# A change to a kernel

A Trainium2 kernel in raw Bass. Each change is traced through the code before it is run; then its result is given, and at the end why.

## The inputs

From the reference program:

~~~python
D_MODEL = 1024
BATCH = 1
SEQ = 512
DEPTH = 2
HEAD_DIM = 64
MOBA_HEADS = 8
MOBA_BLOCK = 256
MOBA_TOPK = 3
MOBA_QCHUNK = 16
DIFF_HEADS = 4
DIFF_HEAD_DIM = 64
DIL_HEADS = 8
DIL_CONFIGS = ((128, 1), (512, 4), (2048, 16))
DIL_BLOCK = 128
MLA_HEADS = 4
MLA_Q_RANK = 256
MLA_KV_RANK = 128
MLA_NOPE_DIM = 128
MLA_ROPE_DIM = 64
MLA_V_DIM = 128
ROPE_THETA = 10000.0
Q_BLOCK = 128
REL_BUCKETS = 32
REL_MAX_DIST = 1024
N_BIAS_HEADS = MOBA_HEADS + DIFF_HEADS + DIL_HEADS
D_FF = 2816
CONV_WIDTH = 3
EPS = 1e-6
NEG = -1e30
N_EVEN = (DEPTH + 1) // 2
N_ODD = DEPTH // 2
MOBA_W = MOBA_HEADS * HEAD_DIM
DIFF_QK_W = DIFF_HEADS * 2 * DIFF_HEAD_DIM
DIFF_V_W = DIFF_HEADS * 2 * DIFF_HEAD_DIM
EVEN_IN_SPLIT = (MOBA_W, MOBA_W, MOBA_W, DIFF_QK_W, DIFF_QK_W, DIFF_V_W)
EVEN_IN = sum(EVEN_IN_SPLIT)
EVEN_MIX = MOBA_W + DIFF_V_W
DIL_W = DIL_HEADS * HEAD_DIM
ODD_IN_SPLIT = (DIL_W, DIL_W, DIL_W, MLA_Q_RANK, MLA_KV_RANK, MLA_ROPE_DIM)
ODD_IN = sum(ODD_IN_SPLIT)
def setup_inputs(seed=0):
    out = dict(first_inputs(seed))
    for name, value in second_inputs(seed + 1).items():
        if name != "x":
            out[name + "_2"] = value
    return out
def setup_inputs(seed=0):
    import zlib
    import numpy as np
    out = dict(_drawn_inputs(seed))
    spreads = {}
    factors = {'diff_lambda': 4.474,
     'diff_subln': 2.765,
     'odd_norm1': 7.144,
     'mla_q_norm': 8.0,
     'mla_kv_norm': 8.0,
     'ffn_conv_b': 3.023,
     'qk_norm_q_2': 7.352,
     'qk_norm_k_2': 6.979,
     'conv_b_2': 4.908}
    for name, (base, spread) in spreads.items():
        noise = np.random.default_rng([zlib.crc32(name.encode()), seed]).standard_normal(out[name].shape)
        drawn = base * np.exp(spread * noise) if base else spread * noise
        out[name] = __import__('jax').numpy.asarray(drawn.astype(out[name].dtype))
    for name, factor in factors.items():
        out[name] = (out[name] * factor).astype(out[name].dtype)
    return out
~~~

## The kernel

This version passes the check below. Parts that the changes do not touch are left out, as marked.

~~~python
from contextlib import ExitStack
import math
import numpy as np
import concourse.bass as bass
from concourse import mybir
F = mybir.dt.float32
FR = mybir.dt.float32r
ALU = mybir.AluOpType
ACT = mybir.ActivationFunctionType
S = 512
P = 128
DT = 8
# ... lines 13 to 44 left out
def counts(kind, seg=None, fin=0, mix=0):
# ... lines 46 to 53 left out
    elif kind in ("causal", "na", "diff"):
# ... lines 55 to 78 left out
    elif kind == "axial_kv":
        c.update(a=1, b=3, v=1, k=1, d=2 + TURN_LINKS, r=1)
    elif kind == "pool":
        c.update(a=1, pl=4)
    c["w"] = 1 if kind == "v" else 0
    return c
# ... lines 85 to 96 stand in the diff
    ("moba_q0", counts("q0", "moba_q0")), ("moba_v", counts("v", "moba_v", fin=1)), ("moba", counts("causal", "moba_qk")),
    ("diff_q0", counts("q0", "diff_q0")), ("diff_v", counts("v", "diff_v")), ("diff", counts("diff", "diff_qk")),
    ("out0", counts("out", "out0")),
    ("up0", counts("up1", "up0")), ("down0", counts("out", "down0")),
    ("mla_cq", counts("mla_cq", "mla_cq", fin=1)), ("norm_cq", counts("norm_small")), ("dil_v", counts("v", "dil_v")),
    ("mla_kv", counts("mla_kv", "mla_kv")), ("norm_ckv", counts("norm_small")), ("dil_q0", counts("q0", "dil_q0")),
    ("dil", counts("causal", "dil_qk")),
# ... lines 104 to 136 left out
def build(nc, x_in, weights, consts, cols_in, lam_in, rel_in, rpb_in, strips_rel, strips_na, out):
    with ExitStack() as ctx:
        def sb(name, shape, dt=F, stack=None):
            return (stack or ctx).enter_context(nc.sbuf_tensor(name, shape, dt))
        def sem(name):
            return ctx.enter_context(nc.semaphore(name))
# ... lines 143 to 154 left out
        region.close()
        region = ExitStack()
        yh = sb("yh", [P, 12, S], FR, region)
        yl = sb("yl", [P, 12, S], FR, region)
        inner = ExitStack()
        mh = sb("mh", [P, DT, S], FR, inner)
        ml = sb("ml", [P, DT, S], FR, inner)
# ... lines 162 to 171 stand in the diff
        y_tok = [sb(f"y_tok{i}", [P, QT, P], F, inner) for i in range(2)]
        strip = [sb(f"strip{i}", [P, STRIP], F, inner) for i in range(2)]
        inner.close()
        region.close()
        region = ExitStack()
        squares = sb("squares", [P, DT, S], F, region)
        region.close()
# ... lines 179 to 183 left out
        sb("under_band", [P, DT, S], F, region)
        band = sb("band", [P, 4, 3, BAND], F, region)
        region.close()
        fence = sb("fence", [P, 2 * FT * S])
        raw = [sb(f"raw{i}", [P, 1536]) for i in range(2)]
        wh = [sb(f"wh{i}", [P, 1536], FR) for i in range(2)]
        wl = [sb(f"wl{i}", [P, 1536], FR) for i in range(2)]
# ... lines 191 to 197 stand in the diff
        onesblk = sb("onesblk", [P, P])
        perm = [sb(f"perm{i}", [P, P]) for i in range(2)]
        rope = sb("rope", [P, 2, S])
# ... lines 201 to 218 left out
        onehot = strip[0][0:32, 0:640]
        negmask = strip[1][0:20, 0:640]
        ubias = sb("ubias", [P, 640])
# ... lines 222 to 227 stand in the diff
        raw_q, cosine_q, sine_q = (rotary[:, n, :] for n in range(3))
        maps = probs, late_maps
        turned_q, scaled_v, axial_key, axial_v = strip[0][:, 0:S], strip[1][:, 0:S], kr_sb, tmp[4]
        PA, PB, S0, S1, T0, T1, O0, O1 = (
            ctx.enter_context(nc.psum_tensor(n, [P, S], F))
            for n in ("PA", "PB", "S0", "S1", "T0", "T1", "O0", "O1"))
        SB, TB, OB = (S0, S1), (T0, T1), (O0, O1)
        POOL_U, POOL_Y = (S0, S1, T0, T1), (O0, O1, T0, T1)
        GATE, VALUE, GELU, PROD = S0, S1, T0, T1
        den_ready, den_copied, diff_ready = sem("den_ready"), sem("den_copied"), sem("diff_ready")
        const_in, table_in = sem("const_in"), sem("table_in")
        x_arrived = [sem(f"x_arrived{j}") for j in range(DT // 2)]
        skew_out = [sem(f"skew_out{i}") for i in range(3)]
        rope_in, rope_free = sem("rope_in"), sem("rope_free")
        raw_in = [sem("raw_in0"), sem("raw_in1")]
        w_head, w_split, entry_done = sem("w_head"), sem("w_split"), sem("entry_done")
        pa_taken, pb_taken = sem("pa_taken"), sem("pb_taken")
        s_ready, s_taken, p_ready = sem("s_ready"), sem("s_taken"), sem("p_ready")
        pt_ready, pt_copied = sem("pt_ready"), sem("pt_copied")
        o_ready, o_taken = sem("o_ready"), sem("o_taken")
        yt_ready, y_hi, y_split = sem("yt_ready"), sem("y_hi"), sem("y_split")
        strip_in = [[sem(f"strip_in{i}{s}") for s in range(2)] for i in range(2)]
        v_ready, v_copied, v_turned = sem("v_ready"), sem("v_copied"), sem("v_turned")
        sq_ready, acc_done, st_ready = sem("sq_ready"), sem("acc_done"), sem("st_ready")
        std_ready, rs_ready = sem("std_ready"), sem("rs_ready")
        inv_ready, spread_ready, xs_ready = sem("inv_ready"), sem("spread_ready"), sem("xs_ready")
        sum_ready, root_ready, token_ready = sem("sum_ready"), sem("root_ready"), sem("token_ready")
        sm_sq, sm_ss, sm_std, sm_f, sm_hi, sm_split = (
            sem(n) for n in ("sm_sq", "sm_ss", "sm_std", "sm_f", "sm_hi", "sm_split"))
        hh_ready, h_ready, x_post = sem("hh_ready"), sem("h_ready"), sem("x_post")
        gate_f = sem("gate_f")
        gelu_ready, act_f, act_hi, act_split = sem("gelu_ready"), sem("act_f"), sem("act_hi"), sem("act_split")
        m_f, m_hi, m_split, gate_ready, gate_done = sem("m_f"), sem("m_hi"), sem("m_split"), sem("gate_ready"), sem("gate_done")
        dvc = sem("dve_chain")
        yn_ss, yn_std, y_normed = sem("yn_ss"), sem("yn_std"), sem("y_normed")
        ax_sq, ax_ss, ax_n, ax_rot, ax_done = (sem(n) for n in ("ax_sq", "ax_ss", "ax_n", "ax_rot", "ax_done"))
# ... lines 264 to 269 stand in the diff
        lam_dot, lam_exp, u_ready, u_done = sem("lam_dot"), sem("lam_exp"), sem("u_ready"), sem("u_done")
        stored = sem("stored")
        block = ctx.enter_context(nc.Block())
        NTABLE, NFIRST = 7, 5
        def difference_bank(g):
            return (PA, PB, PB, O0)[g]
# ... lines 276 to 282 left out
        def _(sp):
# ... lines 284 to 296 left out
            def strips(name, i, layer, s, b):
                sp.wait_ge(s_taken, b["u"] + 2 + (0, 1, 8, 16)[i])
                at = strips_at[i % 2][s]
                if name == "na_qk":
                    head = layer * 8 + 2 * i + s
# ... lines 302 to 307 left out
                else:
                    head = {"moba_qk": 2 * i + s, "diff_qk": 8 + i, "dil_qk": 12 + 2 * i + s}[name]
# ... lines 310 to 393 left out
        def _(pe):
            mm = nc.tensor.matmul
# ... lines 396 to 521 left out
            def attention(b, b0, kind, last_parts=(), last_plan=()):
# ... lines 523 to 526 left out
                turns = Y_TURN[kind]
                end = turns[3]
                if kind == "axial":
                    parts = sum((q_parts(axial_turn(b, n)) for n in (1, 2, 3)), []) + list(last_parts)
                else:
                    parts = sum((qk_parts({**b, **{n: b[n] + m * g for n, m in (("e", 2), ("a", 1), ("b", 1))}},
# ... lines 533 to 539 stand in the diff
                    return S if full else (t // 2 % 4 + 1) * P
                def score(t):
                    g, head, qt = t // 8, t % 2, t // 2 % 4
                    if kind == "axial":
                        if t % 8 == 0:
                            pe.wait_ge(ax_done, b["r"] + g + 1)
                    elif t == 0:
                        pe.wait_ge(pa_taken, b0["a"] + 2)
                        pe.wait_ge(pb_taken, b0["b"] + 2)
                    elif t % 8 == 0:
                        pe.wait_ge(pa_taken, b["a"] + g + 1)
                        pe.wait_ge(pb_taken, b["b"] + g + 1)
# ... lines 552 to 557 stand in the diff
                       start=True, stop=True).then_inc(s_ready, 1)
                for t in range(end + 1):
                    if t < 32 and t % 2 == 0:
                        score(t); score(t + 1)
                    late = kind == "axial" and t in turns[0:2]
                    if t in turns and not late:
                        (y_turn if kind == "diff" else den_turn)(b, turns.index(t), kind)
# ... lines 565 to 575 left out
                    if 0 <= tt < 32:
# ... lines 577 to 580 left out
                        transposed(tt, span(tt)).then_inc(pt_ready, 1)
# ... lines 582 to 584 left out
                    if 0 <= tv < 32:
                        if tv == 0:
                            pe.wait_ge(y_split, 2 * b["g"] + 1)
                        g, head = tv // 8, tv % 2
# ... lines 589 to 616 left out
            def y_turn(b, g, kind):
                pe.wait_ge(y_normed, b["df"] + g + 1)
                if g == 0:
                    pe.wait_ge(pa_taken, b["a"] + 3 + 1)
# ... lines 621 to 626 left out
            def q_part(b, lo, hi):
                for k in range(lo, hi):
                    s = k // 4
                    if k == 0:
                        pe.wait_ge(pa_taken, b["a"] + 1)
# ... lines 632 to 642 left out
            def q_turn(b):
# ... lines 644 to 647 left out
                mm(PA[:, :], perm[1][:, :], turned_q, start=True, stop=True).then_inc(ax_rot, 1)
            def k_sum(bb, r_):
                pe.wait_ge(pb_taken, bb + 1)
                pe.wait_ge(ax_sq, r_ + 1)
                mm(PB[:, :], onesblk[:, :], tmp[3][:, :], start=True, stop=True).then_inc(ax_ss, 1)
# ... lines 653 to 978 left out
        def _(act):
            A = nc.scalar.activation
            def skew(dst, src, semaphore):
                act.dma_start(dst, src.rearrange("h (c n) -> h c n", c=1).to_broadcast(dst.shape)).then_inc(semaphore, 16)
            def root(b, copy=True):
# ... lines 984 to 986 left out
                if copy:
                    act.wait_ge(spread_ready, b["n"] + 1)
                    A(rs[:, :], O0[:, :], ACT.Copy).then_inc(rs_ready, 1)
            def sum_root(b):
                act.wait_ge(sum_ready, b["k"] + 1)
                A(acc[:, :], O1[:, :], ACT.Sqrt, scale=1.0 / 1024, bias=eps[:, 0:1]).then_inc(root_ready, 1)
            def renew(j, gain_at, buf):
                A(tile(hh, j), tile(x, j), ACT.Copy, scale=cols[:, bass.ds(gain_at + j, 1)]).then_inc(hh_ready, 1)
                A(buf, tile(x, j), ACT.Square).then_inc(sq_ready, 1)
            def renew_out(b, gain_at):
                with act.Fori(0, 4) as i:
                    for j, (bank, taken) in enumerate(((PA, pa_taken), (PB, pb_taken))):
                        n = 2 * i + j
                        act.wait_ge(xs_ready, b["xs"] + n + 1)
                        A(tile(hh, n), bank[:, :], ACT.Copy, scale=cols[:, bass.ds(gain_at + n, 1)]).then_inc(hh_ready, 1)
                        act.wait_ge(h_ready, b["h"] + n + 1)
                        act.wait_ge(acc_done, b["s"] + 2 * i + 1)
                        A(tmp[j][:, :], bank[:, :], ACT.Square).then_inc(sq_ready, 1)
                        A(tile(x, n), bank[:, :], ACT.Copy).then_inc(taken, 1)
            def square_out(b, e_per=1, of_x=False):
                with act.Fori(0, 4) as i:
                    for j, (bank, taken, key) in enumerate(((PA, pa_taken, "a"), (PB, pb_taken, "b"))):
# ... lines 1009 to 1013 left out
                        A(tmp[j][:, :], tile(x, 2 * i + j) if of_x else bank[:, :], ACT.Square).then_inc(sq_ready, 1)
# ... lines 1015 to 1018 left out
            def norm_small(src, n, D, at, dst):
                for j in range(n):
                    A(tmp[j % 2][:, :], src(j), ACT.Square).then_inc(sm_sq, 1)
                act.wait_ge(sm_ss, 1 if at == 0 else 2)
                A(tmp[2][:, :], O0[:, :], ACT.Sqrt, scale=1.0 / D, bias=eps[:, 0:1]).then_inc(sm_std, 1)
                for j in range(n):
                    act.wait_ge(sm_f, at + j + 1)
                    A(dst(j), tmp[3 + j % 2][:, :], ACT.Copy).then_inc(sm_hi, 1)
            def soften(u, t, L, free=None, to=probs):
                act.wait_ge(s_taken, u + t + 3)
# ... lines 1029 to 1034 stand in the diff
                A(probsT[t % 2][:, 0:L], TB[t % 2][:, 0:L], ACT.Copy).then_inc(pt_copied, 1)
            def attention(b, kind, ytile, early=None, gain=None, late={}):
                u, turns = b["u"], Y_TURN[kind]
                full = kind in ("na", "axial")
                scale = SUBG if kind == "diff" else 1.0
                act.wait_ge(o_taken, u + 2)
                for t in range(turns[3] + (2 if kind == "diff" else 4)):
                    if t == 4 and early is not None:
                        early()
                    if kind == "axial" and t < 24 and t % 8 == TURN["root"]:
                        q_root(axial_turn(b, t // 8 + 1)["r"])
                    if t < 32:
                        soften(u, t, S if full else (t // 2 % 4 + 1) * P,
                               (diff_ready, 4 * b["df"] + max(t // 2 - 1, 0)) if kind == "diff" else None,
# ... lines 1049 to 1054 stand in the diff
                        act.wait_ge(o_ready, u + 2 * n)
                        L = (n % 4 + 1) * P
                        A(probsT[n % 2][:, 0:L], TB[n % 2][:, 0:L], ACT.Copy).then_inc(pt_copied, 2)
                    tt = t - 2
                    if kind != "diff" and 0 <= tt < 32:
                        copy_turned(u, tt, S if full else (tt // 2 % 4 + 1) * P)
                    if kind == "axial" and t < 24:
# ... lines 1062 to 1071 left out
                    if kind == "diff" and t >= 15 and t % 8 == 7:
                        act.wait_ge(yn_ss, 4 * b["df"] + 4 * (t // 8))
                        A(rs4[:, 4:8], ss[:, 0:4], ACT.Sqrt, scale=1.0 / P, bias=eps[:, 0:1]).then_inc(yn_std, 1)
                    if kind == "diff" and t - 1 in turns:
                        g = turns.index(t - 1)
                        act.wait_ge(yt_ready, 2 * (b["g"] + g) + 3)
                        A(tile(yh, ytile + g), difference_bank(g)[:, :], ACT.Copy, scale=scale).then_inc(y_hi, 2)
                    if kind != "diff" and t - 1 in turns:
# ... lines 1080 to 1082 left out
                        A(flat_y(g), (PB if g < 3 else O0)[:, :], ACT.Copy).then_inc(den_copied, 1)
                    if kind != "diff" and t - 3 in turns:
                        g = turns.index(t - 3)
                        act.wait_ge(o_taken, u + 8 * g + 8 + 2)
                        A(tile(yh, ytile + g), flat_y(g), ACT.Copy).then_inc(y_hi, 2)
            def turn_square(taken, at):
                act.wait_ge(taken, at)
                A(tmp[3][:, :], tmp[2][:, :], ACT.Square).then_inc(ax_sq, 1)
            def q_square(at, gain):
                turn_square(pa_taken, at)
                A(turned_q, tmp[2][:, :], ACT.Copy, scale=gain).then_inc(ax_n, 1)
            def k_root(r_):
                act.wait_ge(ax_ss, r_ + 1)
                A(tmp[3][:, :], PB[:, :], ACT.Sqrt, scale=1.0 / 64, bias=eps[:, 0:1]).then_inc(pb_taken, 1)
            def q_root(r_):
                act.wait_ge(ax_ss, r_ + 1)
                A(rq_root, PB[:, 0:8], ACT.Sqrt, scale=1.0 / 64, bias=eps[:, 0:1]).then_inc(pb_taken, 1)
            def head_raw(h):
                act.wait_ge(qr_ready, h + 1)
                A(raw_q, PA[:, :], ACT.Copy).then_inc(qr_raw, 1)
            def head_query(h):
                act.wait_ge(qn_ready, h + 1)
                A(head_q[h % 2], PA[:, :], ACT.Copy, scale=-MLA_SCALE).then_inc(pa_taken, 1)
            def mla(b):
                u = b["u"]
                for t in range(20):
# ... lines 1109 to 1117 left out
                    if q == 3 and h >= 1:
                        act.wait_ge(yt_ready, 2 * (b["g"] + h - 1) + 3)
                        A(tile(yh, 4 + h - 1), head_bank(h - 1)[:, :], ACT.Copy).then_inc(y_hi, 2)
            def up(b, f):
                with act.Fori(0, FT) as i:
                    act.wait_ge(gate_f, b["z"] + i + 1)
                    A(GELU[:, :], tmp[0][:, :], f).then_inc(gelu_ready, 1)
                    act.wait_ge(act_f, b["z"] + i + 1)
                    A(tile(acth, i), PROD[:, :], ACT.Copy).then_inc(act_hi, 1)
            def merge(b, l):
                with act.Fori(0, 4) as i:
                    for q in range(6):
                        n = q % 3
                        act.wait_ge(pa_taken, b["a"] + 6 * i + q + 2)
                        act.wait_ge(pb_taken, b["b"] + 6 * i + q + 1)
                        bias = cols[:, bass.ds(CAT["b_gate"] + l * CPER + 8 * n + 2 * i + q // 3, 1)]
                        A(tmp[0][:, :], tmp[3][:, :], ACT.Sigmoid, bias=bias).then_inc(gate_done, 1)
                        if n == 2:
                            j = 2 * i + q // 3
                            act.wait_ge(m_f, b["m"] + j + 1)
                            A(tile(mh, j), tmp[1][:, :], ACT.Copy).then_inc(m_hi, 1)
# ... lines 1139 to 1153 left out
            for j in range(DT):
                act.wait_ge(x_arrived[j // 2], 16)
                A(hh[:, j, :], x[:, j, :], ACT.Copy, scale=cols[:, CAT["even_norm1"] + j:CAT["even_norm1"] + j + 1]
                  ).then_inc(hh_ready, 1)
            for j in range(DT):
                A(squares[:, j, :], x[:, j, :], ACT.Square).then_inc(sq_ready, 1)
            act.wait_ge(u_done, 1)
            skew(strips_rel[0:8], ubias[0:8, 0:640], skew_out[0])
# ... lines 1162 to 1167 stand in the diff
            sum_root(H("up0")); up(H("up0"), ACT.Gelu); renew_out(H("down0"), CAT["odd_norm1"])
            b = H("mla_cq")
            root(b)
            act.wait_ge(pb_taken, b["b"] + 2)
# ... lines 1172 to 1177 stand in the diff
            sum_root(H("up1")); up(H("up1"), ACT.Gelu); square_out(H("down1"), 2, True)
            b = H("norm_final")
            root(b, False); renew_norm(b, CAT["mix_pre"])
            with act.Fori(0, LAYERS2) as l:
                bk, b, ax = H("axial_kv", l), H("pool", l), H("axial", l)
# ... lines 1183 to 1187 left out
                for t, bank in enumerate(POOL_U):
# ... lines 1189 to 1192 left out
                    A(V[:, t, :], bank[:, :], ACT.Copy, scale=rsT[:, t:t + 1]).then_inc(u_copied, 1)
                gain = cols[:, bass.ds(CAT["gain_q"] + l * CPER, 1)]
                q_square(b["a"] + 2, gain)
                for g, bank in enumerate(POOL_U):
# ... lines 1197 to 1199 left out
                    A(yh[:, 4 + g, :], bank[:, :], ACT.Copy).then_inc(pool_hi, 1)
# ... lines 1201 to 1216 left out
        def _(dve):
            v = nc.vector
            TT, TS, STT = v.tensor_tensor, v.tensor_scalar, v.scalar_tensor_tensor
            chain = {"base": 0, "n": 0}
            def link(ins):
                ins.then_inc(dvc, 1)
# ... lines 1223 to 1231 left out
            def sum_factor(b):
                dve.wait_ge(root_ready, b["k"] + 1)
                v.reciprocal(rs[:, :], acc[:, :]).then_inc(dvc, 1)
            def sum_waited(b):
                dve.wait_ge(dvc, b["d"] + D0 + 1)
            def clear(b):
                v.memset(acc[:, :], 0.0).then_inc(acc_done, 1)
            def remainder(b, j, gain_at):
                dve.wait_ge(hh_ready, b["h"] + j + 1)
                STT(out=tile(hl, j), in0=tile(x, j), scalar=cols[:, bass.ds(gain_at + j, 1)],
                    in1=tile(hh, j).bitcast(F), op0=ALU.mult, op1=ALU.subtract).then_inc(h_ready, 1)
            def add_squares(b, j, buf):
                dve.wait_ge(sq_ready, b["q"] + j + 1)
                dve.wait_ge(acc_done, b["s"] + j + 1)
                TT(acc[:, :], acc[:, :], buf, ALU.add).then_inc(acc_done, 1)
# ... lines 1247 to 1266 left out
            def norm_post(b, gcol, gain_at):
# ... lines 1268 to 1270 left out
                def renew(j):
# ... lines 1272 to 1275 left out
                    TT(x[:, j, :], x[:, j, :], tmp[3 + j % 2][:, :], ALU.add).then_inc(x_post, 1)
                split_renewed(b, gain_at, renew)
            def norm_small(d, src, n, gcol, at, dst):
# ... lines 1279 to 1284 left out
                for j in range(n):
                    dve.wait_ge(sm_hi, at + j + 1)
                    TT(dst[1](j), tmp[3 + j % 2][:, :], dst[0](j).bitcast(F), ALU.subtract).then_inc(sm_split, 1)
                dve.wait_ge(sm_split, at + n)
            def v_copy(b):
                dve.wait_ge(o_ready, b["u"] + 2)
                for t in range(QT):
                    if t < QT - 1:
                        dve.wait_ge(v_ready, 3 * b["w"] + t + 1)
                    else:
                        dve.wait_ge(entry_done, b["e"] + 6)
                    TS(V[:, t, :], (S0, S1, T0, T1)[t][:, :], rsT[:, t:t + 1], None, ALU.mult).then_inc(v_copied, 1)
            def score(u, t, kind, L, bias):
                dve.wait_ge(s_ready, u + t + 2)
# ... lines 1299 to 1315 left out
            def y_divide(b, g):
                dve.wait_ge(o_ready, b["u"] + 8 * g + 8 + 2)
                dve.wait_ge(den_copied, b["dc"] + g + 1)
                TT(flat_y(g), flat_y(g), OB[g % 2][:, :], ALU.mult).then_inc(o_taken, 8)
            def y_rest(b, ytile, g):
                dve.wait_ge(y_hi, 2 * (b["g"] + g) + 2)
                TT(yl[:, ytile + g, :], flat_y(g), yh[:, ytile + g, :].bitcast(F), ALU.subtract).then_inc(y_split, 2)
# ... lines 1323 to 1336 left out
            def y_norm(b, g):
                dve.wait_ge(yn_std, b["df"] + g + 1)
                link(v.reciprocal(rs4[:, 0:4], rs4[:, 4:8]))
                for qt in range(QT):
                    y = y_tok[g % 2][:, qt, :]
                    ins = TS(y, y, rs4[:, qt:qt + 1], None, ALU.mult)
                    if qt < 3:
                        link(ins)
                    else:
                        ins.then_inc(y_normed, 1)
            def mask_strip(g, head, at):
                dve.wait_ge(strip_in[g % 2][head], at)
                st = strips_at[g % 2][head][:, 0:STRIP].rearrange("p (j k) -> p j k", j=14)
# ... lines 1350 to 1355 stand in the diff
                    op1=ALU.mult).then_inc(pa_taken, 1)
            def take_k(b, g):
                dve.wait_ge(entry_done, b["e"] + 4)
                TT(keys[g % 2][:, :], PB[:, :], rs[:, :], ALU.mult).then_inc(pb_taken, 1)
            def attention(b, kind, ytile, after=None, gate=None, late={}):
                u, turns = b["u"], Y_TURN[kind]
                full = kind in ("na", "axial")
                per_group = 16 * STRIP_PARTS.get(kind, STRIP_PARTS["causal"])
                arrived = lambda g: 16 * b["st"] + per_group * (g // 2 + 1)
                ahead = lambda g: {**b, "e": b["e"] + 2 * g}
# ... lines 1366 to 1368 left out
                for t in range(turns[3] + (3 if kind == "diff" else 5)):
                    g, head, qt = t // 8, t % 2, t // 2 % 4
                    if kind == "na" and t < 24 and t % 8 in (4, 5):
                        mask_strip(g + 1, head, arrived(g + 1))
                    if t < 32:
                        if not full and qt == 0:
                            dve.wait_ge(strip_in[g % 2][head], arrived(g))
# ... lines 1376 to 1385 left out
                    if kind == "axial" and t < 24:
# ... lines 1387 to 1390 left out
                            q_cosine(bn["r"])
                        if t % 8 == TURN["turn"]:
                            q_turned(bn)
# ... lines 1394 to 1408 stand in the diff
                    if kind == "diff" and t >= 16 and t % 8 == 0:
                        y_norm(b, t // 8 - 2)
                    if kind != "diff" and t - 2 in turns:
                        y_divide(b, turns.index(t - 2))
                    if kind != "diff" and t - 4 in turns:
                        y_rest(b, ytile, turns.index(t - 4))
                    if kind == "diff" and t - 2 in turns:
                        g = turns.index(t - 2)
                        dve.wait_ge(y_hi, 2 * (b["g"] + g) + 2)
                        STT(out=yl[:, ytile + g, :], in0=difference_bank(g)[:, :], scalar=SUBG,
                            in1=yh[:, ytile + g, :].bitcast(F), op0=ALU.mult, op1=ALU.subtract).then_inc(y_split, 2)
# ... lines 1420 to 1432 left out
            def turn(c, bb, r_, dst):
# ... lines 1434 to 1437 left out
                TT(dst, tmp[0][:, :], tmp[1][:, :], ALU.add).then_inc(ax_done, 1)
            def q_turned(b):
                dve.wait_ge(ax_rot, b["r"] + 1)
                link(STT(out=PA[:, :], in0=PA[:, :], scalar=-0.125, in1=rope[:, 1, :], op0=ALU.mult, op1=ALU.mult))
                TT(queries[b["turn"] % 2][:, :], tmp[0][:, :], PA[:, :], ALU.add).then_inc(ax_done, 1)
            def scale_q(b):
# ... lines 1444 to 1447 left out
                TT(tmp[2][:, :], PA[:, :], rs[:, :], ALU.mult).then_inc(pa_taken, 1)
            def axial_kv(b, l):
# ... lines 1450 to 1453 left out
                TT(tmp[2][:, :], PB[:, :], rs[:, :], ALU.mult).then_inc(pb_taken, 1)
                TT(scaled_v, PA[:, :], rs[:, :], ALU.mult).then_inc(pa_taken, 1)
# ... lines 1456 to 1460 left out
            def head_cosine(h):
                dve.wait_ge(qr_raw, h + 1)
                STT(out=cosine_q, in0=raw_q, scalar=-MLA_SCALE, in1=rope[:, 0, :], op0=ALU.mult,
                    op1=ALU.mult).then_inc(pa_taken, 1)
# ... lines 1465 to 1467 left out
            def head_turn(b, h):
# ... lines 1469 to 1472 left out
                dve.wait_ge(pa_taken, b["a"] + 2 * h + 2)
                TT(head_qr[h % 2], cosine_q, sine_q, ALU.add).then_inc(qr_done, 1)
# ... lines 1475 to 1543 left out
            def conv(dst, src, col, taps, last):
                w = lambda k: cols[:, bass.ds(col + k, 1)]
                link(TS(dst[:, :], src[:, :], w(taps[0][0]), w(3), ALU.mult, ALU.add))
                for n, (k, d) in enumerate(taps[1:]):
                    lo, hi = (d, S) if d > 0 else (0, S + d)
                    ins = STT(out=dst[:, lo:hi], in0=src[:, lo - d:hi - d], scalar=w(k), in1=dst[:, lo:hi], op0=ALU.mult,
# ... lines 1550 to 1552 left out
                    else:
                        ins.then_inc(last, 1)
            def up(b, col, two):
                per = 5 if two else 2
                taps = [(1, 0), (0, 1), (2, -1)] if two else [(2, 0), (1, 1), (0, 2)]
                def unit(i, gate_bank):
# ... lines 1559 to 1562 left out
                    TT(GATE[:, :], gate_bank[:, :], rs[:, :], ALU.mult).then_inc(pa_taken, 1)
                    dve.wait_ge(pa_taken, b["a"] + i + 2)
# ... lines 1565 to 1567 left out
                    TT((VALUE if two else tmp[2])[:, :], PB[:, :], rs[:, :], ALU.mult).then_inc(pb_taken, 1)
# ... lines 1569 to 1573 left out
                    TT(PROD[:, :], GELU[:, :], tmp[2][:, :], ALU.mult).then_inc(act_f, 1)
                    dve.wait_ge(act_hi, b["z"] + i + 2)
                    TT(tile(actl, i), PROD[:, :], tile(acth, i).bitcast(F), ALU.subtract).then_inc(act_split, 1)
# ... lines 1577 to 1583 left out
            def take_gate(b, n):
                dve.wait_ge(gate_ready, 24 * b["l"] + n + 1)
                dve.wait_ge(gate_done, 24 * b["l"] + n + 1)
                TT(tmp[3][:, :], PA[:, :], rs[:, :], ALU.mult).then_inc(pa_taken, 1)
            def merge(b):
                def tiles(i, taken):
                    chain_at(b["d"] + i * 2)
                    for q in range(6):
# ... lines 1592 to 1596 left out
                        if n == 0:
                            if taken == 0 or q:
                                dve.wait_ge(m_split, b["m"] + j)
                            TT(tmp[1][:, :], PB[:, :], tmp[0][:, :], ALU.mult).then_inc(pb_taken, 1)
                        else:
                            TT(tmp[2][:, :], PB[:, :], tmp[0][:, :], ALU.mult).then_inc(pb_taken, 1)
                            dve.wait_ge(pb_taken, b["b"] + 6 * i + q + 2)
                            ins = TT(tmp[1][:, :], tmp[1][:, :], tmp[2][:, :], ALU.add)
                            if n == 1:
                                link(ins)
                            else:
                                ins.then_inc(m_f, 1)
                        if n == 2:
                            dve.wait_ge(m_hi, b["m"] + j + 1)
                            TT(tile(ml, j), tmp[1][:, :], tile(mh, j).bitcast(F), ALU.subtract).then_inc(m_split, 1)
# ... lines 1612 to 1615 left out
            def pooling(b, kv, ax, l):
                def remainder_of(g):
                    dve.wait_ge(pool_hi, b["pl"] + g + 1)
                    TT(yl[:, 4 + g, :], POOL_U[g][:, :], yh[:, 4 + g, :].bitcast(F), ALU.subtract).then_inc(pool_split, 1)
# ... lines 1620 to 1629 left out
                turn(-0.125, ax["b"], ax["r"], q_sb[:, :])
                for g, bank in enumerate(POOL_Y):
                    dve.wait_ge(pool_yhi, b["pl"] + g + 1)
                    STT(out=yl[:, 4 + g, :], in0=bank[:, :], scalar=cols[:, bass.ds(CAT["pool_scale"] + l * CPER + g, 1)],
                        in1=yh[:, 4 + g, :].bitcast(F), op0=ALU.mult, op1=ALU.subtract)
            SUBG = stats[:, 53:54]
# ... lines 1636 to 1641 stand in the diff
            chain_at(0)
            dve.wait_ge(const_in, 16 * NFIRST)
            dve.wait_ge(u_ready, 2)
            link(STT(out=ubias[0:20, 0:S], in0=S0[0:20, :], scalar=-1.0, in1=negmask[:, 0:S], op0=ALU.mult, op1=ALU.add))
            STT(out=ubias[0:20, S:640], in0=S1[0:20, 0:P], scalar=-1.0, in1=negmask[:, S:640], op0=ALU.mult,
# ... lines 1647 to 1653 left out
            link(TT(lame[:, 0:1], lame[:, 1:2], lame[:, 0:1], ALU.subtract))
            link(TS(neglam, lame[:, 0:1], -LAM_INIT, None, ALU.add))
            link(TS(SUBG, cols[:, CAT["subln"]:CAT["subln"] + 1], 1.0 - LAM_INIT, None, ALU.mult))
# ... lines 1657 to 1663 stand in the diff
            up(H("up0"), CAT["conv0"], False); x_add(H("down0"), 2, CAT["odd_norm1"])
            b, low = H("mla_cq"), H("mla_kv")
            def take_low(b, j):
                dve.wait_ge(entry_done, b["e"] + j % 2 + 3)
                TT(c3[j][:, :], (PA, PB)[j % 2][:, :], rs[:, :], ALU.mult).then_inc((pa_taken, pb_taken)[j % 2], 1)
# ... lines 1669 to 1674 left out
            take_low(low, 2); take_low(low, 3)
            chain_at(low["d"])
            dve.wait_ge(rope_in, 16)
            dve.wait_ge(pb_taken, low["b"] + 2)
            link(TT(probsT[0][:, :], c3[3][:, :], rope[:, 0, :], ALU.mult))
            dve.wait_ge(kr_rot, 1)
            link(TT(probsT[1][:, :], O1[:, :], rope[:, 1, :], ALU.mult))
# ... lines 1682 to 1688 stand in the diff
            mla(m)
            v.memset(held[0], 0.0).then_inc(rope_free, 1)
            x_add(H("out1"), 1, CAT["ffn_norm1"])
# ... lines 1692 to 1747 left out
        for kind, tile_at in enumerate((0, 1, QT - 1)):
# ... lines 1749 to 1775 left out
def weight_streams(a):
# ... lines 1777 to 1786 left out
    low = stationary(np.pad(o[:, 1536:1984], ((0, 0), (0, 64))))
# ... lines 1788 to 1796 left out
    for l in range(2):
# ... lines 1798 to 1810 left out
        rows = a["w_branch_2"][l].copy()
        rows[0] = rows[0].reshape(2, 4, 64, 1024).transpose(1, 0, 2, 3).reshape(512, 1024)
# ... lines 1813 to 1856 left out
~~~

## The check

Each version is built for the chip and then run in the instruction-level simulator with its race detector on. The run must end, and the outputs must be finite and agree with the reference within bounds. A version can fail by a data race, a semaphore race, a deadlock, NaN or inf, wrong values, a read of memory that it has not written, or a refusal by the build. The simulator fills memory that was never written with NaN and refuses most reads of bytes that still belong to an earlier tile.

## Change 1, to the kernel above

~~~diff
--- before.py
+++ after.py
@@ -85,12 +85,17 @@
 UNIT_LINKS = {"causal": 0, "na": 2, "diff": 8 + 1 + 3, "axial": 3 * 3, "mla": 4}
 TURN_LINKS = 2
 SUM_STEP = 4
-FILL = {"moba": [3, 3, 2, 2, 3, 3, 0, 0], "axial": [3, 3, 2, 0, 0, 0, 0, 0]}
-FILL["diff"] = FILL["dil"] = FILL["na"] = FILL["moba"]
+SPLIT_KINDS = ("moba", "diff", "dil")
+FILL = {"na": [3, 3, 2, 2, 3, 3, 0, 0] * 3, "axial": [3, 3, 2, 0, 0, 0, 0, 0] * 3,
+        "moba": [3, 3, 3, 3, 4, 3, 3, 2, 3, 3, 2, 0, 2, 2, 2, 2, 0, 2, 2, 2, 2, 0, 0, 0]}
+FILL["diff"] = FILL["dil"] = FILL["moba"]
+Q_SCALE, Q_LOW = {3: 1, 8: 2, 16: 3, 29: 4}, {5: 1, 10: 2, 18: 3, 31: 4}
+K_SCALE, K_LOW = {5: 1, 11: 2, 21: 3, 35: 4}, {7: 1, 13: 2, 22: 3, 37: 4}
+TAKE_OF = {"moba": 0, "diff": 4, "dil": 8}
 Q_AT, K_AT = 3, 6
-Y_TURN = {"moba": (15, 23, 27, 35), "diff": (20, 28, 33, 41)}
-Y_TURN["axial"] = (15, 23, 27, 35)
-Y_TURN["dil"] = Y_TURN["na"] = Y_TURN["moba"]
+Y_TURN = {"moba": (14, 23, 27, 35), "diff": (20, 28, 33, 41)}
+Y_TURN["axial"] = Y_TURN["na"] = (15, 23, 27, 35)
+Y_TURN["dil"] = Y_TURN["moba"]
 TURN = dict(scale=3, square=3, sum=5, cosine=5, turn=6, root=6, invert=7)
 PHASES1 = [
     ("x_in", counts("x_in")),
@@ -162,10 +167,13 @@
         inner.close()
         inner = ExitStack()
         V = sb("V", [P, QT, S], F, inner)
-        q_sb = sb("q_sb", [P, S], F, inner)
-        k_sb = sb("k_sb", [P, S], F, inner)
-        qr_sb = sb("qr_sb", [P, S], F, inner)
-        kr_sb = sb("kr_sb", [P, S], F, inner)
+        whole = ExitStack()
+        q_sb = sb("q_sb", [P, S], F, whole)
+        k_sb = sb("k_sb", [P, S], F, whole)
+        qr_sb = sb("qr_sb", [P, S], F, whole)
+        kr_sb = sb("kr_sb", [P, S], F, whole)
+        whole.close()
+        stacked = [sb(f"stacked{i}", [P, S], FR, inner) for i in range(4)]
         biased = [sb(f"biased{i}", [P, S], F, inner) for i in range(2)]
         probs = [sb(f"probs{i}", [P, S], F, inner) for i in range(2)]
         probsT = [sb(f"probsT{i}", [P, S], F, inner) for i in range(2)]
@@ -191,7 +199,11 @@
         tmps = sb("tmps", [P, 5, S])
         tmp = [tmps[:, i, :] for i in range(5)]
         rs = sb("rs", [P, S])
-        acc = sb("acc", [P, S])
+        whole = ExitStack()
+        acc = sb("acc", [P, S], F, whole)
+        whole.close()
+        in_acc = sb("in_acc", [P, S], FR)
+        low = [sb(f"low{i}", [P, S], FR) for i in range(3)]
         cols = sb("cols", [P, NCOLS])
         ident = sb("ident", [P, P])
         ones = sb("ones", [P, P])
@@ -222,6 +234,11 @@
         strips_at = strip, [tmps[:, 2 * i:2 * i + 2, :].rearrange("p a n -> p (a n)") for i in range(2)]
         c3 = [biased[0], biased[1], probs[0], probs[1]]
         queries, keys = (q_sb, qr_sb), (k_sb, kr_sb)
+        behind = [t[:, 2 * S:3 * S] for t in (wh[0], wh[1], wl[0], wl[1])]
+        q_stack = (stacked[0][:, :], stacked[1][:, :]), (behind[0], behind[1])
+        k_high_twice = (stacked[2][:, :], stacked[3][:, :]), (behind[2], in_acc[:, :])
+        k_low_once = (low[0][:, :], low[1][:, :]), (low[2][:, :], behind[3])
+        rows = slice(0, 64), slice(64, 128)
         key_rope = tmp[4]
         differences = tmp[3], tmp[4]
         head_q, head_k, head_qr, head_v = ([mix[:, 2 * n + i, :] for i in range(2)] for n in range(4))
@@ -264,6 +281,7 @@
         qn_ready, kn_ready, qr_ready, qr_raw, qr_rot, qr_done = (
             sem(n) for n in ("qn_ready", "kn_ready", "qr_ready", "qr_raw", "qr_rot", "qr_done"))
         rot_taken = sem("rot_taken")
+        q_scaled, q_high, k_scaled, k_high = (sem(n) for n in ("q_scaled", "q_high", "k_scaled", "k_high"))
         kr_rot, kr_done = sem("kr_rot"), sem("kr_done")
         band_in, pool_u, u_copied, band_ready, pool_hi, pool_split, pool_out, pool_yhi = (
             sem(n) for n in ("band_in", "pool_u", "u_copied", "band_ready", "pool_hi", "pool_split", "pool_out", "pool_yhi"))
@@ -533,7 +551,7 @@
                                           *((y_split, 2 * b["g"] + 1) if kind == "diff" else
                                             (den_copied, b["dc"] + max(g - 1, 0))))
                                  for g in range(3)), []) + list(last_parts)
-                slots = FILL[kind] * 3 + list(last_plan)
+                slots = FILL[kind] + list(last_plan)
                 slots += [0] * (end + 1 - len(slots))
                 assert sum(slots) == len(parts)
                 def span(t):
@@ -552,6 +570,12 @@
                     if t < 2:
                         pe.wait_ge(v_copied, 4 * b["v"] - 3 + t)
                     pe.wait_ge(s_taken, u + t + 1)
+                    if kind in SPLIT_KINDS:
+                        q = q_stack[g % 2][head][:, qt * P:qt * P + P]
+                        mm(SB[head][:, 0:span(t)], q, k_high_twice[g % 2][head][:, 0:span(t)], start=True, stop=False)
+                        mm(SB[head][:, 0:span(t)], q, k_low_once[g % 2][head][:, 0:span(t)], start=False,
+                           stop=True).then_inc(s_ready, 1)
+                        return
                     r = slice(64 * head, 64 * head + 64)
                     mm(SB[head][:, 0:span(t)], queries[g % 2][r, qt * P:qt * P + P],
                        (axial_key if kind == "axial" else keys[g % 2])[r, 0:span(t)],
@@ -1029,6 +1053,16 @@
                 act.wait_ge(*(free or (pt_ready, u + t + 1)))
                 A(to[t % 2][:, 0:L], biased[t % 2][:, 0:L], ACT.Exp, scale=-1.0, bias=mn[:, t % 8:t % 8 + 1],
                   accum_out=den[:, t % 8:t % 8 + 1]).then_inc(p_ready, 1)
+            def query_high(n):
+                act.wait_ge(q_scaled, n + 1)
+                A(q_stack[n % 2][0][rows[0], :], PA[rows[0], :], ACT.Copy)
+                A(q_stack[n % 2][1][rows[1], :], PA[rows[1], :], ACT.Copy).then_inc(q_high, 1)
+            def key_high(n):
+                act.wait_ge(k_scaled, n + 1)
+                for head in range(2):
+                    A(k_high_twice[n % 2][head][rows[head], :], PB[rows[head], :], ACT.Copy)
+                A(k_high_twice[n % 2][0][rows[1], :], PB[rows[0], :], ACT.Copy)
+                A(k_high_twice[n % 2][1][rows[0], :], PB[rows[1], :], ACT.Copy).then_inc(k_high, 1)
             def copy_turned(u, t, L):
                 act.wait_ge(pt_ready, u + t + 3)
                 act.wait_ge(o_ready, u + t + 1)
@@ -1049,6 +1083,10 @@
                                maps[t // 2 % 2] if kind == "diff" else probs)
                     if t in late:
                         late[t]()
+                    if kind in SPLIT_KINDS and t in Q_SCALE and (Q_SCALE[t] < 4 or kind == "moba"):
+                        query_high(TAKE_OF[kind] + Q_SCALE[t])
+                    if kind in SPLIT_KINDS and t in K_SCALE and (K_SCALE[t] < 4 or kind == "moba"):
+                        key_high(TAKE_OF[kind] + K_SCALE[t])
                     if kind == "diff" and t % 2 and 0 <= t - 5 < 32:
                         n = (t - 5) // 2
                         act.wait_ge(pt_ready, u + 2 * n + 4)
@@ -1162,6 +1200,7 @@
             act.wait_ge(lam_dot, 2)
             A(lame, lam2, ACT.Exp).then_inc(lam_exp, 1)
             root(H("moba_v"))
+            query_high(0); key_high(0)
             attention(H("moba"), "moba", 0, lambda: skew(strips_rel[8:20], ubias[8:20, 0:640], skew_out[1]))
             attention(H("diff"), "diff", 4)
             renew_out(H("out0"), CAT["ffn_norm0"])
@@ -1172,6 +1211,7 @@
             norm_small(lambda j: c3[j][:, :], 2, 256, 0, lambda j: yh[:, 8 + j, :])
             act.wait_ge(pa_taken, H("mla_kv")["a"] + 2)
             norm_small(lambda j: c3[2][:, :], 1, 128, 2, lambda j: yh[:, 10, :])
+            query_high(TAKE_OF["dil"]); key_high(TAKE_OF["dil"])
             attention(H("dil"), "dil", 0, late={26: lambda: head_raw(0), 30: lambda: head_query(0)})
             mla(H("mla"))
             renew_out(H("out1"), CAT["ffn_norm1"])
@@ -1350,6 +1390,23 @@
                 link(STT(out=st, in0=st, scalar=-1.0,
                          in1=namask[:, :].rearrange("p (j k) -> p j k", j=1).to_broadcast([P, 14, 64]),
                          op0=ALU.mult, op1=ALU.add))
+            def scale_query(b):
+                dve.wait_ge(entry_done, b["e"] + 3)
+                STT(out=PA[:, :], in0=PA[:, :], scalar=-0.125, in1=rs[:, :], op0=ALU.mult, op1=ALU.mult).then_inc(q_scaled, 1)
+            def scale_key(b):
+                dve.wait_ge(entry_done, b["e"] + 4)
+                TT(PB[:, :], PB[:, :], rs[:, :], ALU.mult).then_inc(k_scaled, 1)
+            def query_low(n):
+                dve.wait_ge(q_high, n + 1)
+                q = q_stack[n % 2]
+                TT(q[0][rows[1], :], PA[rows[0], :], q[0][rows[0], :].bitcast(F), ALU.subtract)
+                TT(q[1][rows[0], :], PA[rows[1], :], q[1][rows[1], :].bitcast(F), ALU.subtract).then_inc(pa_taken, 1)
+            def key_low(n):
+                dve.wait_ge(k_high, n + 1)
+                for head in range(2):
+                    r = rows[head]
+                    ins = TT(k_low_once[n % 2][head][r, :], PB[r, :], k_high_twice[n % 2][head][r, :].bitcast(F), ALU.subtract)
+                ins.then_inc(pb_taken, 1)
             def take_q(b, g):
                 dve.wait_ge(entry_done, b["e"] + 3)
                 STT(out=queries[g % 2][:, :], in0=PA[:, :], scalar=-0.125, in1=rs[:, :], op0=ALU.mult,
@@ -1394,15 +1451,26 @@
                         if t % 8 == TURN["invert"]:
                             dve.wait_ge(pb_taken, bn["b"] + 2)
                             link(v.reciprocal(rq_of[(g + 1) % 2], rq_root))
-                    elif t < 24 and t % 8 == Q_AT:
+                    elif kind == "na" and t < 24 and t % 8 == Q_AT:
                         take_q(ahead(g), g + 1)
-                    if kind != "axial" and t < 24 and t % 8 == K_AT:
+                    if kind == "na" and t < 24 and t % 8 == K_AT:
                         take_k(ahead(g), g + 1)
+                    if kind in SPLIT_KINDS:
+                        n = TAKE_OF[kind]
+                        of = lambda m: ahead(m - 1) if m < 4 else after
+                        if t in Q_LOW and (Q_LOW[t] < 4 or kind == "moba"):
+                            query_low(n + Q_LOW[t])
+                        if t in Q_SCALE and (Q_SCALE[t] < 4 or kind == "moba"):
+                            scale_query(of(Q_SCALE[t]))
+                        if t in K_LOW and (K_LOW[t] < 4 or kind == "moba"):
+                            key_low(n + K_LOW[t])
+                        if t in K_SCALE and (K_SCALE[t] < 4 or kind == "moba"):
+                            scale_key(of(K_SCALE[t]))
                     if gate is not None and t == 35:
                         take_gate(gate, 0)
-                    if after is not None and t == 29:
+                    if kind == "axial" and t == 29:
                         take_q(after, 0)
-                    if after is not None and t == 36:
+                    if kind == "axial" and t == 36:
                         take_k(after, 0)
                     if t in late:
                         late[t]()
@@ -1636,6 +1704,9 @@
             creds = ([entry_done] * 2 + [pa_taken, pb_taken, s_ready] + [s_taken] * 2 + [p_ready] * 2 + [pt_ready] * 2
                      + [pt_copied] * 2 + [o_ready] * 2 + [o_taken] * 2 + [yt_ready, y_split, gelu_ready, act_hi, gate_done])
             v.memset(eps[:, :], EPS).then_inc(dvc, 1)
+            for i in range(2):
+                v.memset(k_low_once[i][0][rows[1], :].bitcast(F), 0.0)
+                v.memset(k_low_once[i][1][rows[0], :].bitcast(F), 0.0)
             for k, s in enumerate(creds):
                 v.memset(stats[:, 64 + k:65 + k], 0.0).then_inc(s, 1)
             D0 = 1
@@ -1657,7 +1728,7 @@
             D0 = 5
             H = here
             factor(H("moba_v")); spread_factor(H("moba_v"))
-            take_q(H("moba_q0"), 0); take_k(H("moba_q0"), 0); v_copy(H("moba_v"))
+            scale_query(H("moba_q0")); scale_key(H("moba_q0")); query_low(0); key_low(0); v_copy(H("moba_v"))
             attention(H("moba"), "moba", 0, H("diff_q0"))
             v_copy(H("diff_v")); attention(H("diff"), "diff", 4)
             x_add(H("out0"), 1, CAT["ffn_norm0"])
@@ -1682,7 +1753,9 @@
             norm_small(H("norm_ckv")["d"], lambda j: c3[2][:, :], 1, CAT["kv_norm"], 2,
                        (lambda j: yh[:, 10, :], lambda j: yl[:, 10, :]))
             TT(key_rope[:, :], probsT[0][:, :], probsT[1][:, :], ALU.add).then_inc(kr_done, 1)
-            take_q(H("dil_q0"), 0); take_k(H("dil_q0"), 0)
+            scale_query(H("dil_q0")); scale_key(H("dil_q0"))
+            v.memset(k_low_once[1][1][rows[0], :].bitcast(F), 0.0)
+            query_low(TAKE_OF["dil"]); key_low(TAKE_OF["dil"])
             m = H("mla")
             attention(H("dil"), "dil", 0, late={28: lambda: head_cosine(0), 33: lambda: head_key(0),
                                                 35: lambda: head_turn(m, 0), 36: lambda: head_values(m, 0)})
~~~

### Trace

1. Inventory, in diff order.
- Constants: `FILL` becomes flat lists of 24 slots, the `Q_SCALE/Q_LOW/K_SCALE/K_LOW` slot maps are added, and the first `moba`/`dil` turn moves from 15 to 14.
- Allocation: `q_sb..kr_sb` now sit in a closed stack, with four FR `stacked` tiles after it. `acc` is likewise overlaid by `in_acc`, and `low[0..2]` is new.
- Aliases: `behind` is columns 1024:1536 of `wh`/`wl`; also `q_stack`, `k_high_twice`, `k_low_once`, `rows`.
- Four semaphores are added.
- PE: `score` becomes two K=128 FR matmuls into SB.
- ACT: `query_high`, `key_high` and their calls.
- DVE: `scale_*`, `*_low`, memsets and their calls.

2. Arithmetic. Head 0: q rows 0:64 hold qh and rows 64:128 hold ql. `k_high_twice` holds kh in both halves, so the first matmul gives qh·kh + ql·kh. `k_low_once[..][0]` holds kl in rows 0:64 and zero above, which adds qh·kl. Head 1 mirrors this: qh is in rows[1], ql in rows[0], and kl in rows[1]. Only ql·kl is dropped. `start=True, stop=False` then `start=False, stop=True` forms one group in one bank, with the same `0:span(t)` columns in both. Values hold.

3. Is every byte that a matmul reads written? `q_stack` head 0: rows[0] by ACT, rows[1] by `query_low`; head 1 mirrored. `k_high_twice`: the loop writes [0] rows[0] and [1] rows[1]; the two further copies write [0] rows[1] and [1] rows[0]. `k_low_once`: one half by `key_low`, the other by the memsets `[i][0][rows[1]]` and `[i][1][rows[0]]`. All 128 partitions are covered.

4. Legality. `query_low` reads PA rows 0:64 and q rows 0:64 and writes rows 64:128. The inputs start at one partition and only one is in PSUM, so the one-PSUM-input rule of the Trainium skill's PSUM page is met. The in-place STT/TT on PA and PB write fp32. Memsets go through `.bitcast(F)`. Start partitions are 0 and 64. Nothing illegal shows.

5. Slot counts. The `moba` list sums to 24+16+8 = 48, as the old 16·3. Cumulative: t0 3, t2 9, t4 16, t7 24, t10 32, t15 40, t20 48. With 8 q and 8 k parts per group, q ends at slots 2, 7, 15 and is scaled at 3, 8, 16; k ends at 4, 10, 20 and is scaled at 5, 11, 21. Each scale comes one slot after its data, and the assertion sees the same sum.

6. Does PE deadlock by starting a group before the bank is released? Group 2's q begins at slot 5 and waits for `query_low(1)`, at DVE t=5. That needs ACT's `query_high(1)` after `soften(3)`, whose `pt_ready` target u+4, less two credits, needs two transposes, earlier work for PE. `score(5)` was issued in slot 4. Group 2's k begins at slot 8 against `key_low(1)` at 7; group 3's q at 12 against 10; group 3's k at 17 against 13. No cycle appears.

7. Score waits. At t=8, PE wants `pa_taken` a+2 and `pb_taken` b+2; the lows at 5 and 7 supply them. At 16 they come from 10 and 13, at 24 from 18 and 22. `query_low` and `key_low` keep one increment per take, the same totals as `take_q`/`take_k`.

8. Are buffers overwritten while PE still reads them? `query_high(2)` at ACT t=8 rewrites set 0, last read by `score(7)`. It follows `soften(8)`, which waits `s_taken` u+11; that follows DVE's wait on `s_ready` for score 8, hence completion of score 7, since matmuls complete in order. At t=16 set 1 was last read by score 15, the same case. `key_high` at 11 and 21 is later still. The DVE lows wait on `q_high`/`k_high` and inherit the order.

9. PA/PB between ACT and DVE. `scale_query` increments `q_scaled`, ACT reads PA and increments `q_high`, then DVE reads PA. In `query_high` and `key_high` only the last copy increments; ScalarE is a strict FIFO, so the earlier copies are behind it. In `query_low` the first TT likewise precedes the counted one. PE refills only after `pa_taken`.

10. PB with the moved turn. For g<3 the denominator turn lands in PB. At slot 14, group 2's keys have left by `key_low(2)` at t=13; at 23, by 22. Group 3's k parts (slot 17) carry `den_copied` at least dc+1, from ACT at t=15. The body of `den_turn` is left out, so its own wait cannot be read.

11. Group 4 (`moba` only): scaled at 29 and 35, lows at 31 and 37. DVE runs t<40 and ACT t<39, so all are reached. The condition `<4 or kind == "moba"` bars `after=None`. Scaling k at 35 instead of 36 is one step tighter; `last_plan` is not shown, but slots end at 35.

12. Indices across phases: `moba` n=0..4, `diff` 5..7, `dil` 8..11. ACT and DVE call them in the same order, so each `n+1` wait matches its count. `low` is rebound inside the DVE body, but `key_low` uses `k_low_once`.

13. `behind`: do weights wider than 1024 overwrite it while live? `entry_done` b["e"]+6 for v implies four entries, so 1024 columns each; q and k entries are 8·128 = 1024. A long `down` row would exceed 1024, and it lies between `diff` and `dil`; the added memset of `k_low_once[1][1][rows[0]]` renews the only persistent zero half at risk, since `low[*]` is not shared. MLA weights prefetched during `dil` come from lines left out.

14. `acc` under `in_acc`: `key_high(1)` first writes it at ACT t=3, after the root and factor of `moba_v`. Afterwards `clear` zeroes `acc`; its call site is left out. Space grows by 6 KiB per partition for `low`; the total cannot be formed.

15. Weighing. No printed line yields a fault. The riskiest access is `behind[3]`, whose zero half is closed for `dil` by the repeated memset; next is PB at the moved turn, closed by `key_low(2)` at t=13. What remains lies in unseen weight widths. The forecast is that the version passes.

Verdict before the run: it passes the check (chance of passing: 68 in 100).

### Result

The version passed the check. It also gave the right result on a Trainium2 chip.

## Why change 1 passed

A near version was refused by the build:

~~~text
AssertionError: memset: ap has dtype dt.float32r, which MEMSET cannot write (the compiler back end fails NEFF generation with NCC_IXCG864, an ISA check); memset a float32 bitcast of the access pattern instead, ap.bitcast(dt.float32), which fills it with the constant's float32 bits (a float32r matmul truncates the low 12 mantissa bits of whatever the tile holds)
  line 1926, in kernel: build(nc, dram["x"], {k: dram[f"w_{k}"] for k in streams}, {k: dram[f"c_{k}"] for k in constants},
  line 1256, in build: @block.vector
  line 1708, in _: v.memset(k_low_once[i][0][rows[1], :], 0.0)
~~~

From that version to this one:

~~~diff
--- before.py
+++ after.py
@@ -1706,6 +1706,6 @@
             v.memset(eps[:, :], EPS).then_inc(dvc, 1)
             for i in range(2):
-                v.memset(k_low_once[i][0][rows[1], :], 0.0)
-                v.memset(k_low_once[i][1][rows[0], :], 0.0)
+                v.memset(k_low_once[i][0][rows[1], :].bitcast(F), 0.0)
+                v.memset(k_low_once[i][1][rows[0], :].bitcast(F), 0.0)
             for k, s in enumerate(creds):
                 v.memset(stats[:, 64 + k:65 + k], 0.0).then_inc(s, 1)
@@ -1755,5 +1755,5 @@
             TT(key_rope[:, :], probsT[0][:, :], probsT[1][:, :], ALU.add).then_inc(kr_done, 1)
             scale_query(H("dil_q0")); scale_key(H("dil_q0"))
-            v.memset(k_low_once[1][1][rows[0], :], 0.0)
+            v.memset(k_low_once[1][1][rows[0], :].bitcast(F), 0.0)
             query_low(TAKE_OF["dil"]); key_low(TAKE_OF["dil"])
             m = H("mla")
~~~

The easiest place to break was the zero half of `k_low_once`. `score` reads all 128 partitions of that operand, but `key_low` writes only `rows[head]`; the other 64 must be zeroed by memset. These tiles are float32r: `low` is allocated with `FR`, and `behind[3]` is a slice of `wl[1]`, also `FR`.

The near version issued `v.memset(k_low_once[i][0][rows[1], :], 0.0)` on that dtype. The build stopped at this statement: MEMSET cannot write dt.float32r. The rule comes from the message. Here `.bitcast(F)` changes only the dtype through which the memset writes: same bytes, and zero loses nothing to float32r truncation. The `dil` memset carries the same bitcast; it was not the statement the build reported, and a version with only that one wrong was not run.

With the halves zeroed, the two matmuls give qh·kh + ql·kh + qh·kl, dropping only ql·kl. Reuse of the stacks is ordered: `query_high(2)` follows `soften(8)`, whose `s_taken` target u+11 requires nine increments beyond the two credits, hence score 8. The simulator pass covers its own check; the separate chip run gave the right result.

The trace in hindsight. The forecast was right. Step 4 decided it with "Memsets go through `.bitcast(F)`", though it did not say that a float32r memset is refused. Step 3 shows why the zero halves are needed.

Step 14 is false: "`key_high(1)` first writes it at ACT t=3". `K_SCALE` maps 5 to 1, so the call is at t=5; t=3 is `query_high(1)`. The order claimed after `moba_v`'s `root` is unaffected.

Steps 10, 11, 13 and 14 rested partly on left-out lines: `den_turn`'s body, `last_plan`, weight widths, the calls of `clear`. Step 5's part order also relies on unprinted `qk_parts`. The pass settles that these raise no fault in the simulator, and that the build finds the space.

To carry over. When a change adds a memset on a float32r tile, check that it writes through a float32 bitcast, and that it and the partial writers together cover every partition the matmul reads.
